# A change to a kernel

A Trainium2 kernel in Tile. Each change is traced through the code before it is run; then its result is given, and at the end why.

## The inputs

From the reference program:

~~~python
D_MODEL = 1024
BATCH = 1
SEQ = 1024
DEPTH = 1
DEC_BATCH = 8
DEC_SEQ = 4
PAST_LEN = 8192
PAGE_SIZE = 128
POOL_WINDOWS = (2, 4, 8, 16)
POOL_GROUPS = len(POOL_WINDOWS)
POOL_WIDTH = D_MODEL
POOL_GROUP_DIM = POOL_WIDTH // POOL_GROUPS
POOL_HIST = max(POOL_WINDOWS) - 1
MLSTM_WIDTH = 2 * D_MODEL
N_HEADS = 4
HEAD_DIM = MLSTM_WIDTH // N_HEADS
CONV_W = 4
PLE_DIM = 256
CHUNK = 128
EPS = 1e-6
F_BIAS_LO = 3.0
F_BIAS_HI = 6.0
SPLIT_SIZES = (POOL_WIDTH, POOL_WIDTH, 2 * MLSTM_WIDTH, MLSTM_WIDTH, MLSTM_WIDTH, MLSTM_WIDTH, 2 * N_HEADS, 2 * D_MODEL)
N_IN = sum(SPLIT_SIZES)
SPLIT_OFFSETS = tuple(int(v) for v in np.cumsum(SPLIT_SIZES)[:-1])
kernel_name = 'hybrid_pool_mlstm_decode_step'
_drawn_inputs = setup_inputs
def setup_inputs(seed: int = 0) -> dict:
    key = jax.random.key(seed)
    ks = jax.random.split(key, 32)
    def nrm(k, shape, s):
        return jax.random.normal(k, shape, jnp.float32) * s
    f_bias = jnp.linspace(F_BIAS_LO, F_BIAS_HI, N_HEADS, dtype=jnp.float32)[None, :] + nrm(ks[21], (DEPTH, N_HEADS), 0.1)
    i_bias = nrm(ks[22], (DEPTH, N_HEADS), 0.1)
    return {
        'x_prompt': nrm(ks[0], (BATCH, SEQ, D_MODEL), 1.0),
        'x_sample': nrm(ks[1], (DEC_BATCH, DEC_SEQ, D_MODEL), 1.0),
        'state_pool': nrm(ks[2], (DEPTH, DEC_BATCH, POOL_HIST, POOL_WIDTH), 1.0),
        'state_conv': nrm(ks[3], (DEPTH, DEC_BATCH, CONV_W - 1, 2 * MLSTM_WIDTH), 1.0),
        'state_mlstm_C': nrm(ks[4], (DEPTH, DEC_BATCH, N_HEADS, HEAD_DIM, HEAD_DIM), HEAD_DIM ** -0.5),
        'state_mlstm_n': nrm(ks[5], (DEPTH, DEC_BATCH, N_HEADS, HEAD_DIM), 0.1),
        'state_mlstm_m': nrm(ks[6], (DEPTH, DEC_BATCH, N_HEADS), 1.0),
        'p_prompt': nrm(ks[7], (DEPTH, BATCH, SEQ, PLE_DIM), 1.0),
        'p_sample': nrm(ks[8], (DEPTH, DEC_BATCH, DEC_SEQ, PLE_DIM), 1.0),
        'norm_w': 1.0 + nrm(ks[9], (DEPTH, D_MODEL), 0.05),
        'w_in': nrm(ks[10], (DEPTH, D_MODEL, N_IN), D_MODEL ** -0.5),
        'b_if': jnp.concatenate([i_bias, f_bias], axis=-1),
        'conv_w': nrm(ks[11], (DEPTH, CONV_W, 2 * MLSTM_WIDTH), CONV_W ** -0.5),
        'conv_b': nrm(ks[12], (DEPTH, 2 * MLSTM_WIDTH), 0.01),
        'pool_w': nrm(ks[13], (DEPTH, POOL_GROUPS, POOL_GROUP_DIM, POOL_GROUP_DIM), POOL_GROUP_DIM ** -0.5),
        'pool_scale': 1.0 + nrm(ks[14], (DEPTH, POOL_WIDTH), 0.05),
        'w_pool_down': nrm(ks[15], (DEPTH, POOL_WIDTH, D_MODEL), POOL_WIDTH ** -0.5),
        'mlstm_norm_w': 1.0 + nrm(ks[16], (DEPTH, MLSTM_WIDTH), 0.05),
        'w_mlstm_down': nrm(ks[17], (DEPTH, MLSTM_WIDTH, D_MODEL), MLSTM_WIDTH ** -0.5),
        'w_out': nrm(ks[18], (DEPTH, D_MODEL, D_MODEL), D_MODEL ** -0.5),
        'w_ple': nrm(ks[19], (DEPTH, PLE_DIM, D_MODEL), PLE_DIM ** -0.5),
        'ple_norm_w': 1.0 + nrm(ks[20], (DEPTH, D_MODEL), 0.05),
        'w_ple_gate': nrm(ks[23], (DEPTH, D_MODEL, D_MODEL), D_MODEL ** -0.5),
        'final_norm_w': 1.0 + nrm(ks[24], (D_MODEL,), 0.05),
    }
def setup_inputs(seed=0):
    import zlib
    import numpy as np
    out = dict(_drawn_inputs(seed))
    spreads = {}
    factors = {'conv_b': 2.695, 'pool_scale': 4.746, 'mlstm_norm_w': 4.308, 'ple_norm_w': 27.224}
    for name, (base, spread) in spreads.items():
        noise = np.random.default_rng([zlib.crc32(name.encode()), seed]).standard_normal(out[name].shape)
        drawn = base * np.exp(spread * noise) if base else spread * noise
        out[name] = __import__('jax').numpy.asarray(drawn.astype(out[name].dtype))
    for name, factor in factors.items():
        out[name] = (out[name] * factor).astype(out[name].dtype)
    return out
~~~

## The kernel

This version passes the check below. Parts that the changes do not touch are left out, as marked.

~~~python
from contextlib import ExitStack
import numpy as np
import concourse.bacc as bacc
import concourse.bass as bass
import concourse.tile as tile
from concourse import bass_utils, mybir
from concourse.masks import make_identity
F32 = mybir.dt.float32
F32R = mybir.dt.float32r
AF = mybir.ActivationFunctionType
ALU = mybir.AluOpType
AX = mybir.AxisListType
PSUM = bass.MemoryType.PSUM
DRAM = bass.MemoryType.DRAM
P = 128
D = 1024
T = 1024
DB, DS = 8, 4
NS = DB * DS
NT = T + NS
H, DH = 4, 512
M = H * DH
KT = D // P
L = 128
NCH = T // L
CW = NT // 3
EPS = 1e-6
NEG = -1e30
BIG = -3e38
PH = 15
PLE = 256
KSC = float(DH) ** -0.5
O_PIN, O_PZ, O_Q, O_K = 0, D, 2 * D, 2 * D + M
O_V = 2 * D + 2 * M
O_O = O_V + M
O_Z = O_O + M
O_IF = O_Z + M
O_GA = O_IF + 2 * H
O_GB = O_GA + D
RATE_A, RATE_S = 1.0, 1.5
XS_POOL = True
class Trunk:
    def __init__(self, ctx, nc, tc, I, O):
        self.ctx, self.nc, self.tc, self.I, self.O = ctx, nc, tc, I, O
        self.n = 0
        self.bg = None
    def pool(self, name, side="left"):
        st = ExitStack()
        kw = dict(reuse_waits="tile")
        p = st.enter_context(self.tc.tile_pool(name=name, bufs=1, side=side, **kw))
        return p, st
    def t(self, pool, shape, tag, dt=F32, bufs=1):
        self.n += 1
        return pool.tile(list(shape), dt, name=f"{tag}_{self.n}", tag=tag, bufs=bufs)
    def mmps(self):
        return self.t(self.ps, [P, 512], "mm", bufs=self.nmm)
    def miscps(self):
        return self.t(self.ps, [P, 512], "misc", bufs=self.nmisc)
    def hi(self, out, in_, scale=None):
        if scale is None:
            self.nc.scalar.activation(out, in_, AF.Copy)
        else:
            self.nc.scalar.activation(out, in_, AF.Identity, scale=scale)
    def lo(self, out, in_, hi, scale=None):
        if scale is None:
            self.nc.vector.tensor_tensor(out=out, in0=in_, in1=hi.bitcast(F32), op=ALU.subtract)
        else:
            self.nc.vector.scalar_tensor_tensor(out=out, in0=in_, scalar=scale, in1=hi.bitcast(F32),
                                                op0=ALU.mult, op1=ALU.subtract)
    def mm3(self, ps, sh, sl, mh, ml, start, stop):
        mm = self.nc.tensor.matmul
        mm(ps, lhsT=sh, rhs=mh, start=start, stop=False)
        mm(ps, lhsT=sh, rhs=ml, start=False, stop=False)
        mm(ps, lhsT=sl, rhs=mh, start=False, stop=stop)
    def rstd(self, pool, ss, n, rows=P):
        nc = self.nc
        ms = self.t(pool, [P, 1], "rs_ms", bufs=3)
        nc.vector.tensor_scalar(out=ms[:rows], in0=ss, scalar1=1.0 / n, scalar2=EPS, op0=ALU.mult, op1=ALU.add)
        r = self.t(pool, [P, 1], "rs_r", bufs=3)
        nc.gpsimd.tensor_tensor(out=r[:rows], in0=ms[:rows], in1=self.mhalf[:rows], op=ALU.pow)
        return r[:rows]
    def load_w(self, ap, n, scale=None):
        nc = self.nc
        kt = ap.shape[0] // P
        out = []
        for k0 in range(0, kt, 4):
            kk = min(4, kt - k0)
            raw = self.t(self.wp, [P, 4, 256], "wraw", bufs=2)
            nc.sync.dma_start(raw[:, :kk, :n], ap[k0 * P:(k0 + kk) * P].rearrange("(k p) n -> p k n", p=P))
            hi = self.t(self.wp, [P, 4, 256], "whi", F32R, bufs=3)
            lo = self.t(self.wp, [P, 4, 256], "wlo", F32R, bufs=3)
            if scale is None:
                self.hi(hi[:, :kk, :n], raw[:, :kk, :n])
                self.lo(lo[:, :kk, :n], raw[:, :kk, :n], hi[:, :kk, :n])
            else:
                for k in range(kk):
                    s = scale[:, k0 + k:k0 + k + 1]
                    self.hi(hi[:, k, :n], raw[:, k, :n], s)
                    self.lo(lo[:, k, :n], raw[:, k, :n], hi[:, k, :n], s)
            for k in range(kk):
                out.append((hi[:, k, :n], lo[:, k, :n], raw[:, k, :n]))
        return out
    def few(self, ps, rows, w):
        kt = len(w)
        for k in range(kt):
            g = slice(32 * (k % 4), 32 * (k % 4) + 32)
            self.nc.tensor.matmul(ps[g, :], lhsT=rows[:, k, :], rhs=w[k][2], start=k < 4, stop=k >= kt - 4)
    def sum4(self, out, ps, pool, groups=4):
        nc = self.nc
        n = out.shape[-1]
        tmp = self.t(pool, [NS, 3, 256], "part")
        for g in range(1, groups):
            nc.scalar.activation(tmp[:, g - 1, :n], ps[32 * g:32 * g + 32, :], AF.Copy)
        nc.vector.tensor_tensor(out=out, in0=ps[0:NS, :], in1=tmp[:, 0, :n], op=ALU.add)
        for g in range(2, groups):
            nc.vector.tensor_tensor(out=out, in0=out, in1=tmp[:, g - 1, :n], op=ALU.add)
    def fm(self, w, f, mov, consume):
        kt = len(w)
        for j in range(3):
            ps = self.mmps()
            for k in range(kt):
                wh, wl = w[k][:2]
                mh, ml = mov[k]
                s = slice(j * CW, (j + 1) * CW)
                self.mm3(ps[:, :CW], wh[:, f * P:(f + 1) * P], wl[:, f * P:(f + 1) * P], mh[:, s], ml[:, s],
                         k == 0, k == kt - 1)
            consume(j, ps)
        if kt == KT:
            self.tick()
    def feed(self, gen, rate):
        self.bg, self.rate, self.acc = gen, rate, 0.0
    def tick(self):
        if self.bg is None:
            return
        self.acc += self.rate
        while self.acc >= 1.0 and self.bg is not None:
            self.acc -= 1.0
            if next(self.bg, None) is None:
                self.bg = None
    def drain(self):
        while self.bg is not None:
            if next(self.bg, None) is None:
                self.bg = None
    def consts(self):
        nc, I = self.nc, self.I
        c = self.cp
        self.ident = self.t(c, [P, P], "ident")
        make_identity(nc, self.ident)
        self.mhalf = self.t(c, [P, 1], "mhalf")
        nc.vector.memset(self.mhalf, -0.5)
        self.ones = self.t(c, [P, 1], "ones")
        nc.vector.memset(self.ones, 1.0)
        self.vc = self.t(c, [P, 72 + P], "vcols")
        self.nw = self.vc[:, 0:8]
    def consts2(self):
        nc, I = self.nc, self.I
        c, vc = self.cp, self.vc
        self.pw = vc[:, 8:16]
        self.pscale, self.mnw = vc[:, 16:24], vc[:, 24:40]
        self.cb = vc[:, 40:72]
        self.cw = vc[:, 72:72 + P].rearrange("p (j f) -> p j f", j=4)
        v1 = self.t(self.ap_, [64, P], "v1")
        for o, n, name in ((8, 8, "ple_norm_w"), (16, 8, "pool_scale"), (24, 16, "mlstm_norm_w"), (40, 32, "conv_b")):
            nc.sync.dma_start(v1[o - 8:o - 8 + n, :], I[name].rearrange("(a b) -> a b", b=P))
        v2 = self.t(self.ap_, [P, P], "v2")
        nc.sync.dma_start(v2, I["conv_w"].rearrange("j (f p) -> (j f) p", p=P))
        ps = self.mmps()
        nc.tensor.transpose(ps[:, 8:72], v1, self.ident[:64, :64])
        nc.tensor.transpose(ps[:, 72:72 + P], v2, self.ident)
        nc.vector.tensor_copy(vc[:, 8:], ps[:, 8:72 + P])
        one = self.t(self.ap_, [P, P], "one")
        nc.gpsimd.memset(one, 1.0)
        tri = self.t(self.ap_, [P, P], "tri")
        nc.gpsimd.affine_select(out=tri, in_=one, pattern=[[1, P]], compare_op=ALU.is_ge, fill=0.0, base=0,
                                channel_multiplier=-1)
        self.cmask = self.t(c, [P, P], "cmask")
        nc.vector.tensor_scalar(out=self.cmask, in0=tri, scalar1=-1.0, scalar2=-NEG, op0=ALU.add, op1=ALU.mult)
        self.bcol = self.t(c, [P, DB], "bcol")
        self.smask = self.t(c, [P, NS], "smask")
        for g in range(4):
            s = slice(32 * g, 32 * g + 32)
            nc.vector.tensor_reduce(out=self.bcol[s, :], in_=self.ident[s, s].rearrange("p (b j) -> p b j", j=DS),
                                    axis=AX.X, op=ALU.add)
            nc.vector.tensor_tensor(out=self.smask[s, :].rearrange("p (b j) -> p b j", j=DS),
                                    in0=tri[s, s].rearrange("p (b j) -> p b j", j=DS),
                                    in1=self.bcol[s, :].unsqueeze(2).to_broadcast([32, DB, DS]), op=ALU.mult)
        nc.vector.tensor_scalar(out=self.smask, in0=self.smask, scalar1=-1.0, scalar2=-NEG, op0=ALU.add, op1=ALU.mult)
        self.brow = self.t(c, [P, DB, NS], "brow")
        nc.gpsimd.memset(self.brow, 0.0)
        for b in range(DB):
            nc.gpsimd.memset(self.brow[:, b, b * DS:(b + 1) * DS], 1.0)
        self.sel = self.t(c, [P, NS], "sel")
        nc.vector.tensor_reduce(out=self.sel, in_=self.ident.rearrange("p (g t) -> p t g", g=4), axis=AX.X,
                                op=ALU.add)
        cnt = self.t(self.ap_, [P, 16], "cnt")
        nc.gpsimd.iota(cnt, pattern=[[1, 16]], base=1, channel_multiplier=0, allow_small_or_imprecise_dtypes=True)
        self.icnt = self.t(c, [P, 16], "icnt")
        nc.vector.reciprocal(self.icnt, cnt)
        self.chist = self.t(c, [P, 32, 24], "chist")
        h1 = self.t(self.ap_, [24, 2 * M], "h1")
        nc.sync.dma_start(h1, I["state_conv"].rearrange("b j f -> (b j) f"))
        for f0 in range(0, 32, 16):
            ps = self.mmps()
            for f in range(16):
                nc.tensor.transpose(ps[:, f * 24:(f + 1) * 24], h1[:, (f0 + f) * P:(f0 + f + 1) * P],
                                    self.ident[:24, :24])
            nc.vector.tensor_copy(self.chist[:, f0:f0 + 16, :], ps[:, :384].rearrange("p (f r) -> p f r", r=24))
    def norm_in(self, between):
        nc, I = self.nc, self.I
        hp = self.hp
        self.hh = self.t(hp, [P, KT, NT], "hh", F32R)
        self.hl = self.t(hp, [P, KT, NT], "hl", F32R)
        self.hs = self.t(hp, [P, KT, NS], "hs")
        self.hmov = [(self.hh[:, k, :], self.hl[:, k, :]) for k in range(KT)]
        v0 = None
        for i0, n in ((0, 3), (3, 3), (6, 3)):
            xs = []
            for i in range(i0, i0 + n):
                rows = P if i < 8 else NS
                x = self.t(self.ap_, [P, D], "x", bufs=6)
                nc.sync.dma_start(x[:rows], I["x_prompt"][i * P:(i + 1) * P, :] if i < 8 else I["x_sample"])
                xs.append((x, rows))
            if v0 is None:
                v0 = self.t(self.ap_, [8, P], "v0")
                nc.sync.dma_start(v0, I["norm_w"].rearrange("(a b) -> a b", b=P))
                ps = self.mmps()
                nc.tensor.transpose(ps[:, :8], v0, self.ident[:8, :8])
                nc.vector.tensor_copy(self.nw, ps[:, :8])
            for i, (x, rows) in enumerate(xs, i0):
                junk = self.t(self.ap_, [P, D], "xj", bufs=2)
                ss = self.t(self.ap_, [P, 1], "xss", bufs=3)
                if i % 3 == 1:
                    nc.vector.scalar_tensor_tensor(out=junk[:rows], in0=x[:rows], scalar=1.0, in1=x[:rows],
                                                   op0=ALU.mult, op1=ALU.mult, accum_out=ss[:rows])
                else:
                    nc.scalar.activation(junk[:rows], x[:rows], AF.Square, accum_out=ss[:rows])
                r = self.rstd(self.ap_, ss[:rows], D, rows)
                eng = nc.gpsimd if XS_POOL else nc.vector
                eng.tensor_scalar(out=x[:rows], in0=x[:rows], scalar1=r, scalar2=None, op0=ALU.mult)
            w = sum(r for _, r in xs)
            for k in range(KT):
                ps = self.mmps()
                for a, (x, rows) in enumerate(xs):
                    nc.tensor.transpose(ps[:, a * P:a * P + rows], x[:rows, k * P:(k + 1) * P],
                                        self.ident[:rows, :rows])
                s = slice(i0 * P, i0 * P + w)
                nw = self.nw[:, k:k + 1]
                self.hi(self.hh[:, k, s], ps[:, :w], nw)
                self.lo(self.hl[:, k, s], ps[:, :w], self.hh[:, k, s], nw)
            if i0 == 0:
                between()
        nc.vector.tensor_tensor(out=self.hs, in0=self.hh[:, :, T:].bitcast(F32), in1=self.hl[:, :, T:].bitcast(F32),
                                op=ALU.add)
    def gates(self):
        nc, I, O = self.nc, self.I, self.O
        a, d, c = self.ap_, self.dp, self.cp
        raw = self.t(a, [P, KT, 8], "gw")
        nc.sync.dma_start(raw, I["w_in"][:, O_IF:O_IF + 8].rearrange("(k p) n -> p k n", p=P))
        wg = self.t(a, [P, KT, P], "gwh", F32R)
        nc.gpsimd.memset(wg.bitcast(F32), 0.0)
        self.hi(wg[:, :, 0:8], raw)
        self.lo(wg[:, :, 32:40], raw, wg[:, :, 0:8])
        g8 = self.t(a, [8, NT], "g8")
        g8l = self.t(a, [8, NT], "g8l")
        for j in range(3):
            s = slice(j * CW, (j + 1) * CW)
            ps = self.mmps()
            for k in range(KT):
                for x in range(2):
                    nc.tensor.matmul(ps[:, :CW], lhsT=wg[:, k], rhs=self.hmov[k][x][:, s], start=k == 0 and x == 0,
                                     stop=k == KT - 1 and x == 1)
            nc.scalar.activation(g8l[:, s], ps[32:40, :CW], AF.Copy)
            nc.vector.tensor_tensor(out=g8[:, s], in0=ps[0:8, :CW], in1=g8l[:, s], op=ALU.add)
        gD = self.t(d, [8, NT], "g8D")
        nc.sync.dma_start(gD, g8)
        yield True
        R, W = H * NCH, L + DS
        gi = self.t(a, [R, W], "gi")
# ... lines 279 to 281 left out
        for x, t_ in ((0, gi), (1, gf)):
# ... lines 283 to 285 left out
            nc.sync.dma_start(bif[:, x:x + 1], I["b_if"][4 * x:4 * x + 4].unsqueeze(1).to_broadcast([4, NCH]))
        nc.sync.dma_start(m0, I["state_mlstm_m"].rearrange("b h -> h b"), allow_slow_non_contiguous=True)
        nc.vector.tensor_scalar(out=gi, in0=gi, scalar1=bif[:, 0:1], scalar2=None, op0=ALU.add)
        nc.vector.tensor_scalar(out=gf, in0=gf, scalar1=bif[:, 1:2], scalar2=None, op0=ALU.add)
# ... lines 290 to 297 left out
        on = self.t(a, [R, W], "gon")
# ... lines 299 to 304 left out
        nc.vector.tensor_tensor_scan(out=m[:, L:], data0=lf[:, L:], data1=gi[:, L:], initial=m0, op0=ALU.add,
                                     op1=ALU.max)
        nc.sync.dma_start(O["new_m_sample"].rearrange("b h -> h b"), m[:, W - 1:W], allow_slow_non_contiguous=True)
        endD = self.t(d, [2, R], "endD")
        nc.sync.dma_start(endD[0].unsqueeze(1), b[:, L - 1:L])
# ... lines 310 to 320 left out
        nc.sync.dma_start(mc, mpD.unsqueeze(1))
        yield True
        nc.vector.scalar_tensor_tensor(out=m[:, :L], in0=b[:, :L], scalar=mc, in1=m[:, :L], op0=ALU.add, op1=ALU.max)
        bm = self.t(a, [R, W], "gbm")
# ... lines 325 to 330 left out
        dec = self.t(a, [R, 2], "gdec")
        for x, s, prev in ((0, slice(0, L), mc), (1, slice(L, W), m0)):
            last = bm[:, s.stop - 1:s.stop]
            nc.scalar.activation(g[:, s], bm[:, s], AF.Exp, bias=prev)
            nc.scalar.activation(w[:, s], av[:, s], AF.Exp, bias=last)
            nc.scalar.activation(dec[:, x:x + 1], last, AF.Exp, bias=prev)
        nc.scalar.activation(e, m, AF.Exp, scale=-1.0)
        bmD = self.t(d, [R, L], "bmD")
# ... lines 339 to 352 left out
        nc.vector.tensor_copy(self.tok, ps[:, :3 * R].rearrange("p (i r) -> p i r", i=3))
        yield True
        self.DD = []
        for h in range(H):
# ... lines 357 to 365 left out
            nc.sync.dma_start(dd.rearrange("c s t -> s c t"), dt)
            self.DD.append(dd)
            yield True
        flat = lambda i: sD[i].rearrange("r t -> (r t)")
        bmb = self.t(a, [P, NS], "bmbs")
        for h in range(H):
# ... lines 372 to 374 left out
        self.emS = self.t(c, [P, 1], "emS")
        nc.sync.dma_start(self.emS, flat(4).unsqueeze(1))
        self.DS = self.t(c, [P, NS], "DS")
        nc.vector.scalar_tensor_tensor(out=self.DS, in0=bmb, scalar=asc, in1=self.smask, op0=ALU.add, op1=ALU.add)
        nc.scalar.activation(self.DS, self.DS, AF.Exp)
        self.gS = self.t(c, [P, 4, NS], "gS")
        self.wS = self.t(c, [P, 4, NS], "wS")
        nc.sync.dma_start(self.gS.rearrange("p h t -> p (h t)"), flat(1).partition_broadcast(P))
        nc.sync.dma_start(self.wS.rearrange("p h t -> p (h t)"), flat(2).partition_broadcast(P))
        self.wcS = self.t(c, [NS, 4], "wcS")
        nc.sync.dma_start(self.wcS, flat(2).rearrange("(h t) -> t h", h=4), allow_slow_non_contiguous=True)
        yield True
    def qk_tile(self, w, f, ft, q_not_k):
        nc = self.nc
        g = self.gp
        h, dt = (ft % 16) // 4, ft % 4
        out = self.t(g, [P, T], "qkout", bufs=2)
        prev = [None]
        wc = lambda j: self.cw[:, j, ft:ft + 1]
        def ev(j, ps):
            z = self.t(g, [P, 3 + CW + 24], "z", bufs=2)
            n = CW if j < 2 else 320
            if j == 0:
                nc.gpsimd.memset(z[:, 0:3], 0.0)
            else:
                nc.gpsimd.tensor_copy(z[:, 0:3], prev[0][:, CW:CW + 3])
            nc.scalar.activation(z[:, 3:3 + n], ps[:, :n], AF.Copy)
            tot = n
            if j == 2:
                zs = z[:, 323:379].rearrange("p (b t) -> p b t", t=7)
                nc.gpsimd.tensor_copy(zs[:, :, 0:3], self.chist[:, ft, :].rearrange("p (b t) -> p b t", t=3))
                nc.scalar.activation(zs[:, :, 3:7], ps[:, 320:CW].rearrange("p (b t) -> p b t", t=DS), AF.Copy)
                tot = 376
                nc.gpsimd.tensor_copy(self.nc27[:, ft, 0:3], z[:, 320:323])
                nc.gpsimd.tensor_copy(self.nc27[:, ft, 3:27].rearrange("p (b t) -> p b t", t=3), zs[:, :, 4:7])
            prev[0] = z
            acc = self.t(g, [P, 376], "acc", bufs=2)
            nc.scalar.activation(acc[:, :tot], z[:, 3:3 + tot], AF.Identity, scale=wc(3), bias=self.cb[:, ft:ft + 1])
            for o in range(3):
                nc.vector.scalar_tensor_tensor(out=acc[:, :tot], in0=z[:, o:o + tot], scalar=wc(o), in1=acc[:, :tot],
                                               op0=ALU.mult, op1=ALU.add)
            sg = self.t(g, [P, 376], "sg", bufs=2)
            nc.scalar.activation(sg[:, :tot], acc[:, :tot], AF.Sigmoid)
            ksc = 1.0 if q_not_k else KSC
            nc.vector.scalar_tensor_tensor(out=out[:, j * CW:j * CW + n], in0=acc[:, :n], scalar=ksc, in1=sg[:, :n],
                                           op0=ALU.mult, op1=ALU.mult)
            if j == 2:
                dst = (self.qs if q_not_k else self.ks)[:, h * 4 + dt, :].rearrange("p (b t) -> p b t", t=DS)
                v = lambda x: x[:, 320:376].rearrange("p (b t) -> p b t", t=7)[:, :, 3:7]
                nc.vector.scalar_tensor_tensor(out=dst, in0=v(acc), scalar=ksc, in1=v(sg), op0=ALU.mult, op1=ALU.mult)
                nc.sync.dma_start(self.qkD[h][:, (0 if q_not_k else 4) + dt, :], out)
        self.fm(w, f, self.hmov, ev)
    def new_conv(self, h, q_not_k):
        nc, O = self.nc, self.O
        f0 = (0 if q_not_k else 16) + h * 4
        ps = self.mmps()
        for f in range(4):
            nc.tensor.transpose(ps[:27, f * P:(f + 1) * P], self.nc27[:, f0 + f, :], self.ident)
        st = self.t(self.gp, [P, 512], "tst", bufs=3)[:27]
        nc.scalar.activation(st, ps[:27, :], AF.Copy)
        s = slice(f0 * P, (f0 + 4) * P)
        nc.sync.dma_start(O["new_conv_prompt"][:, s], st[0:3, :])
        nc.sync.dma_start(O["new_conv_sample"][:, :, s].rearrange("b t f -> (b t) f"), st[3:27, :])
    def tok_group(self, w, kind, h, c0):
        nc = self.nc
        g = self.gp
        def act(st, ps, shape_ps):
            if kind == "v":
                nc.scalar.activation(st, ps, AF.Copy)
            elif kind == "o":
                nc.scalar.activation(st, ps, AF.Sigmoid)
            else:
                nc.scalar.activation(st, ps, AF.Sigmoid)
                nc.vector.tensor_tensor(out=st, in0=ps, in1=st, op=ALU.mult)
# ... lines 449 to 461 left out
        for i in range(0, 8, 2):
            ps = self.mmps()
            for a in range(2):
                for k in range(KT):
                    s = slice((i + a) * P, (i + a + 1) * P)
                    self.mm3(ps[:, a * 256:(a + 1) * 256], self.hh[:, k, s], self.hl[:, k, s], w[k][0], w[k][1],
                             k == 0, k == KT - 1)
            st = self.t(g, [P, 512], "tst", bufs=3)
            act(st, ps, 512)
            nc.sync.dma_start(dst[i * P:(i + 2) * P, c0:c0 + 256].rearrange("(a p) n -> p a n", p=P),
                              st.rearrange("p (a n) -> p a n", a=2))
            if i in (2, 6):
                self.tick()
    def head_gemm(self, h, first=None, then=None):
        I = self.I
        for off, isq in ((O_Q, True), (O_K, False)):
            for g in range(2):
                w = first or self.load_w(I["w_in"][:, off + h * DH + g * 256:off + h * DH + (g + 1) * 256], 256)
                first = None
                for f in range(2):
                    self.qk_tile(w, f, (0 if isq else 16) + h * 4 + g * 2 + f, isq)
                if then is not None:
                    then()
                    then = None
            self.new_conv(h, isq)
        for off, kind in ((O_V, "v"), (O_O, "o"), (O_Z, "z")):
            for g in range(2):
                w = self.load_w(I["w_in"][:, off + h * DH + g * 256:off + h * DH + (g + 1) * 256], 256)
                self.tok_group(w, kind, h, g * 256)
    def attn_setup(self):
        nc = self.nc
        a = self.atp
        self.vhi = [self.t(a, [P, 2, 258], f"vhi{i}", F32R) for i in range(1)]
        self.vlo = [self.t(a, [P, 2, 258], f"vlo{i}", F32R) for i in range(1)]
        for i in range(1):
            nc.gpsimd.memset(self.vhi[i].bitcast(F32), 0.0)
            nc.gpsimd.memset(self.vlo[i].bitcast(F32), 0.0)
            nc.gpsimd.memset(self.vhi[i].bitcast(F32)[:, 0, 256:257], 1.0)
        self.C = self.t(a, [P, 4, 2, 258], "C")
        self.Ch = self.t(a, [P, 4, 2, 258], "Ch", F32R)
        self.Cl = self.t(a, [P, 4, 2, 258], "Cl", F32R)
        nc.gpsimd.memset(self.C, 0.0)
    def attn_step(self, h, c):
        nc, O = self.nc, self.O
# ... lines 506 to 511 left out
        dg = self.t(a, [P, 2, L], "dg", bufs=2)
# ... lines 513 to 534 left out
        num = self.t(self.ps, [P, 2, 512], "num")
        cut = lambda x: ((num[:, 0, :258], x[:, 0, :]), (num[:, 1, :256], x[:, 1, :256]))
        for (o_, mh), (_, ml) in zip(cut(vh), cut(vl)):
            self.mm3(o_, ph, pl, mh, ml, True, c == 0)
        if c:
            qg = self.t(a, [P, 4, L], "t2k", bufs=3)
# ... lines 541 to 556 left out
        for d in range(4):
            for x, n in ((0, 258), (1, 256)):
                kv = self.t(self.ps, [P, 512], "kv", bufs=2)
                self.mm3(kv[:, :n], kh[:, d], kl[:, d], vh[:, x, :n], vl[:, x, :n], True, True)
                if c == 0:
                    nc.vector.tensor_copy(self.C[:, d, x, :n], kv[:, :n])
# ... lines 563 to 586 left out
    def attn(self, h):
        for c in range(NCH):
            self.attn_step(h, c)
            yield True
        self.attn_out(h)
        yield True
    def attn_out(self, h):
        nc, O = self.nc, self.O
        for d in range(4):
            nc.sync.dma_start(O["new_C_prompt"][h, d * P:(d + 1) * P, :].rearrange("p (a n) -> p a n", a=2),
                              self.C[:, d, :, 0:256])
        ps = self.miscps()
        nc.tensor.transpose(ps[:4, :P], self.C[:, :, 0, 256], self.ident)
        st = self.t(self.atp, [4, P], "nst")
        nc.scalar.activation(st, ps[:4, :P], AF.Copy)
        nc.sync.dma_start(O["new_n_prompt"][h].rearrange("(d p) -> d p", p=P), st)
    def sample(self):
        nc, I, O = self.nc, self.I, self.O
# ... lines 605 to 712 left out
    def pool_branch(self):
        nc, I, O = self.nc, self.I, self.O
        a = self.pp
        HW = PH + DS
        UW = PH + 320 + DB * HW
# ... lines 718 to 721 left out
        for g in range(4):
# ... lines 723 to 727 left out
            for f in range(2):
                z = self.t(a, [P, NT], "sz", bufs=2)
                def ev(j, ps, z=z):
                    s = slice(j * CW, (j + 1) * CW)
                    nc.scalar.activation(z[:, s], ps[:, :CW], AF.Sigmoid)
                    nc.vector.tensor_tensor(out=z[:, s], in0=ps[:, :CW], in1=z[:, s], op=ALU.mult)
# ... lines 734 to 737 left out
            for f in range(2):
# ... lines 739 to 742 left out
                prev = [None]
                def ev(j, ps, f=f, ft=ft, ph=ph, pl=pl, prev=prev):
                    u = self.t(a, [P, UW], "u", bufs=2)
                    n = CW if j < 2 else 320
# ... lines 747 to 789 left out
            for f in range(2):
                ft = g * 2 + f
                def ev(j, ps, z=sz[f], ft=ft):
                    s = slice(j * CW, (j + 1) * CW)
                    nc.vector.scalar_tensor_tensor(out=z[:, s], in0=ps[:, :CW], scalar=self.pscale[:, ft:ft + 1],
                                                   in1=z[:, s], op0=ALU.mult, op1=ALU.mult)
# ... lines 796 to 807 left out
    def merge_gates(self, groups):
        nc, I = self.nc, self.I
        for gg in groups:
            x, g = gg // 4, gg % 4
            w = self.load_w(I["w_in"][:, O_GA + gg * 256:O_GA + (gg + 1) * 256], 256)
            for f in range(2):
                z = self.t(self.pp, [P, NT], "sz", bufs=2)
                def ev(j, ps, z=z):
                    s = slice(j * CW, (j + 1) * CW)
                    nc.scalar.activation(z[:, s], ps[:, :CW], AF.Sigmoid)
                self.fm(w, f, self.hmov, ev)
                nc.sync.dma_start(self.sgD[x][g * 2 + f], z)
    def split(self, raw, slot, n=NT):
        pool = self.mpA if slot == "A" else self.mpB
        hi = self.t(pool, [P, NT], "mvh" + slot, F32R, bufs=4)
        lo = self.t(pool, [P, NT], "mvl" + slot, F32R, bufs=4)
        self.hi(hi[:, :n], raw[:, :n])
        self.lo(lo[:, :n], raw[:, :n], hi[:, :n])
        return hi, lo
    def hc_tiles(self, pool, k0, slot, tag="draw"):
        out = []
        for k in range(k0, k0 + 4):
            raw = self.t(pool, [P, NT], tag, bufs=2)
            self.nc.sync.dma_start(raw[:, :T], self.hcD[k // 4][:, k % 4, :])
            out.append(self.split(raw, slot, T))
        return out
    def hc_sample(self, tiles, k0):
        for k, (hi, lo) in enumerate(tiles, k0):
            raw = self.hcS[:, k // 4, k % 4, :]
            self.hi(hi[:, T:], raw)
            self.lo(lo[:, T:], raw, hi[:, T:])
    def downs(self, first):
        nc, I = self.nc, self.I
        e = self.ep
# ... lines 842 to 844 left out
        for half in range(2):
# ... lines 846 to 851 left out
            for g in range(4):
                w = self.load_w(I["w_mlstm_down"][half * D:(half + 1) * D, g * 256:(g + 1) * 256], 256,
                                scale=self.mnw[:, half * 8:half * 8 + 8])
                for f in range(2):
                    ft = g * 2 + f
                    sb = None
                    if half:
                        sb = self.t(e, [P, NT], "sg", bufs=2)
                        nc.sync.dma_start(sb, self.sgD[1][ft])
                    def ev(j, ps, ft=ft, half=half, sb=sb):
                        s = slice(j * CW, (j + 1) * CW)
                        if half == 0:
                            nc.scalar.activation(bm[ft][:, s], ps[:, :CW], AF.Copy)
                            return
                        nc.vector.tensor_tensor(out=bm[ft][:, s], in0=ps[:, :CW], in1=bm[ft][:, s], op=ALU.add)
                        nc.vector.tensor_tensor(out=bm[ft][:, s], in0=bm[ft][:, s], in1=sb[:, s], op=ALU.mult)
                    self.fm(w, f, mov, ev)
        mov = []
# ... lines 870 to 875 left out
        for g in range(4):
            w = self.load_w(I["w_pool_down"][:, g * 256:(g + 1) * 256], 256)
            for f in range(2):
                ft = g * 2 + f
                sa = self.t(e, [P, NT], "sg", bufs=2)
                nc.sync.dma_start(sa, self.sgD[0][ft])
                def ev(j, ps, ft=ft, sa=sa):
                    s = slice(j * CW, (j + 1) * CW)
                    nc.vector.tensor_tensor(out=sa[:, s], in0=ps[:, :CW], in1=sa[:, s], op=ALU.mult)
                    nc.vector.tensor_tensor(out=bm[ft][:, s], in0=bm[ft][:, s], in1=sa[:, s], op=ALU.add)
# ... lines 886 to 889 left out
        nc, I, O = self.nc, self.I, self.O
# ... lines 891 to 932 left out
    def square(self, i, g):
        nc, f = self.nc, self.fp
        n = P if i < 8 else NS
        junk = self.t(f, [P, 256], "junk")
        nc.scalar.activation(junk[:n], self.x2[i][:n, g * 256:(g + 1) * 256], AF.Square,
                             accum_out=self.ss[:n, i, g:g + 1])
    def rows_rstd(self, i):
        nc, f = self.nc, self.fp
        n = P if i < 8 else NS
        ss = self.t(f, [P, 1], "ss", bufs=3)
        nc.vector.tensor_reduce(out=ss[:n], in_=self.ss[:n, i, :], axis=AX.X, op=ALU.add)
        return self.rstd(f, ss[:n], D, n)
    def norm_t(self, i, pool):
# ... lines 946 to 953 left out
        else:
            xh, xl = self.t(pool, [P, KT, NS], "xns"), None
        for k0 in range(0, KT, 4):
            ps = self.miscps()
            for k in range(4):
                nc.tensor.transpose(ps[:, k * P:k * P + n], xn[:n, (k0 + k) * P:(k0 + k + 1) * P], self.ident[:n, :n])
            v = ps.rearrange("p (k r) -> p k r", k=4)[:, :, :n]
            if i == 8:
                nc.vector.tensor_tensor(out=xh[:, k0:k0 + 4, :], in0=v,
                                        in1=self.pw[:, k0:k0 + 4].unsqueeze(2).to_broadcast([P, 4, NS]), op=ALU.mult)
                continue
            self.hi(xh[:, k0:k0 + 4, :n], v)
            self.lo(xl[:, k0:k0 + 4, :n], v, xh[:, k0:k0 + 4, :n])
        return xh, xl
    def tail_ple(self):
        nc, I, O = self.nc, self.I, self.O
# ... lines 970 to 975 left out
        for i in range(3, 8):
            self.xn.append(self.norm_t(i, l))
        for g in range(4):
            c = slice(g * 256, (g + 1) * 256)
            w = self.load_w(I["w_ple_gate"][:, c], 256, scale=self.pw)
            wp = None
            for i in [8] + list(range(8)):
# ... lines 983 to 986 left out
                if i < 8:
                    cols = slice(i * P, (i + 1) * P)
                    xh, xl = self.xn[i]
                    for k in range(2):
                        self.mm3(ps[:, 256:], self.peh[:, k, cols], self.pel[:, k, cols], wp[k][0], wp[k][1], k == 0,
                                 k == 1)
                    for k in range(KT):
                        self.mm3(ps[:, :256], xh[:, k], xl[:, k], w[k][0], w[k][1], k == 0, k == KT - 1)
                    nc.scalar.activation(sg, ps[:, :256], AF.Sigmoid)
                    nc.vector.tensor_tensor(out=sg, in0=ps[:, 256:], in1=sg, op=ALU.mult)
                else:
                    d = self.t(f, [NS, 256], "dlt")
                    self.few(ps[:, :256], xs, w)
                    wp = self.load_w(I["w_ple"][:, c], 256)
                    self.few(ps[:, 256:], self.pes, wp)
                    self.sum4(d, ps[:, :256], f)
# ... lines 1003 to 1014 left out
    def run(self):
        ctx, tc = self.ctx, self.tc
        def psum(name, mm, misc):
            st = ExitStack()
            self.nmm, self.nmisc = mm, misc
            self.ps = st.enter_context(tc.tile_pool(name=name, bufs=1, space=PSUM, reuse_waits="tile"))
            return st
        _ps = psum("psA", 7, 1)
        self.dp = ctx.enter_context(tc.tile_pool(name="dram", bufs=1, space=DRAM))
        d = self.dp
        self.qkD = [self.t(d, [P, 8, T], f"qkD{h}") for h in range(H)]
        self.vD = [self.t(d, [T, DH], f"vD{h}") for h in range(H)]
        self.oD = [self.t(d, [T, DH], f"oD{h}") for h in range(H)]
        self.zD = [self.t(d, [T, DH], f"zD{h}") for h in range(H)]
        self.hcD = [self.t(d, [P, 4, T], f"hcD{h}") for h in range(H)]
        self.vSD = self.t(d, [H, NS, DH], "vSD")
        self.oSD = self.t(d, [H, NS, DH], "oSD")
        self.zSD = self.t(d, [H, NS, DH], "zSD")
        self.actD = [self.t(d, [P, NT], f"actD{k}") for k in range(KT)]
        self.sgD = [[self.t(d, [P, NT], f"sgD{x}{k}") for k in range(KT)] for x in range(2)]
        self.cp, _c = self.pool("const")
        self.wp, _w = self.pool("weights")
        self.hp, _h = self.pool("hT", "right")
        self.ap_, _a = self.pool("start", "right")
        self.consts()
        first = []
        self.norm_in(lambda: first.append(self.load_w(self.I["w_in"][:, O_Q:O_Q + 256], 256)))
        self.consts2()
        _a.close()
        self.ap_, _a = self.pool("gates", "right")
        self.gp, _g = self.pool("gemm")
        self.qs = self.t(self.cp, [P, 16, NS], "qs")
        self.ks = self.t(self.cp, [P, 16, NS], "ks")
        self.hcS = self.t(self.cp, [P, H, 4, NS], "hcS")
        self.nc27 = self.t(self.cp, [P, 32, 27], "nc27")
        gates = self.gates()
        def then():
            next(gates)
            self.feed(gates, 0.5)
        for h in range(H):
            if h == 0:
                self.head_gemm(h, first[0], then)
            else:
                self.head_gemm(h)
            self.drain()
            if h == 0:
                _ps.close()
                _ps = psum("ps", 3, 1)
                _a.close()
                self.atp, _at = self.pool("attn", "right")
                self.attn_setup()
            self.feed(self.attn(h), 0.45)
        _g.close()
        self.pp, _p = self.pool("gates2")
        _s = []
        last = self.bg
        def rest():
            yield from last
            _at.close()
            self.sp, st = self.pool("sample", "right")
            _s.append(st)
            self.rate = RATE_S
            yield from self.sample()
        self.feed(rest(), RATE_A)
        self.merge_gates(range(5))
        _p.close()
        self.pp, _p = self.pool("poolb")
        self.pool_branch()
        _p.close()
        self.mpA, _ma = self.pool("movA")
        self.pp, _p = self.pool("gates3")
        self.merge_gates(range(5, 7))
        first = self.hc_tiles(self.pp, 0, "A", "sz")
        self.merge_gates(range(7, 8))
        self.drain()
        _s[0].close()
        _p.close()
        _h.close()
        _ps.close()
        _ps = psum("psD", 6, 2)
        self.mpB, _mb = self.pool("movB", "right")
        self.ep, _e = self.pool("downs")
        self.downs(first)
        _e.close()
        _ma.close()
        self.fp, _f = self.pool("tail")
        self.tail_out()
        _mb.close()
        self.lp, _l = self.pool("last", "right")
        self.tail_ple()
        for st in (_l, _f, _w, _c, _ps):
            st.close()
INS = dict(x_prompt=(T, D), x_sample=(NS, D), state_pool=(DB, PH, D), state_conv=(DB, 3, 2 * M),
           state_mlstm_C=(DB, H, DH, DH), state_mlstm_n=(DB, H, DH), state_mlstm_m=(DB, H), p_prompt=(T, PLE),
           p_sample=(NS, PLE), norm_w=(D,), w_in=(D, O_GB + D), b_if=(2 * H,), conv_w=(4, 2 * M), conv_b=(2 * M,),
           pool_w=(4, 256, 256), pool_scale=(D,), w_pool_down=(D, D), mlstm_norm_w=(M,), w_mlstm_down=(M, D),
           w_out=(D, D), w_ple=(PLE, D), ple_norm_w=(D,), w_ple_gate=(D, D), final_norm_w=(D,))
OUTS = dict(y_prompt=((T, D), (1, T, D)), y_sample=((NS, D), (DB, DS, D)),
            new_pool_prompt=((PH, D), (1, 1, PH, D)), new_pool_sample=((DB, PH, D), (1, DB, PH, D)),
            new_conv_prompt=((3, 2 * M), (1, 1, 3, 2 * M)), new_conv_sample=((DB, 3, 2 * M), (1, DB, 3, 2 * M)),
            new_C_prompt=((H, DH, DH), (1, 1, H, DH, DH)), new_C_sample=((DB, H, DH, DH), (1, DB, H, DH, DH)),
            new_n_prompt=((H, DH), (1, 1, H, DH)), new_n_sample=((DB, H, DH), (1, DB, H, DH)),
            new_m_prompt=((H,), (1, 1, H)), new_m_sample=((DB, H), (1, DB, H)))
def kernel(**inputs):
    nc = bacc.Bacc("TRN2", target_bir_lowering=False, num_devices=1)
    I = {k: nc.dram_tensor(k, s, F32, kind="ExternalInput").ap() for k, s in INS.items()}
    O = {k: nc.dram_tensor(k, s, F32, kind="ExternalOutput").ap() for k, (s, _) in OUTS.items()}
    with tile.TileContext(nc, schedule_with_timeline_sim=True) as tc, ExitStack() as ctx:
        Trunk(ctx, nc, tc, I, O).run()
    arrays = {k: np.ascontiguousarray(np.asarray(inputs[k]).reshape(s)) for k, s in INS.items()}
    res = bass_utils.run_bass_kernel_spmd(nc, [arrays], core_ids=[0]).results[0]
    return tuple(np.asarray(res[k]).reshape(s) for k, (_, s) in OUTS.items())
~~~

## The check

Each version is built for the chip and then run in the instruction-level simulator with its race detector on. The run must end, and the outputs must be finite and agree with the reference within bounds. A version can fail by a data race, a semaphore race, a deadlock, NaN or inf, wrong values, a read of memory that it has not written, or a refusal by the build. The simulator fills memory that was never written with NaN and refuses most reads of bytes that still belong to an earlier tile. Tile gives a tile its slot at its first write; tiles of one tag take their slots in the order in which the code first writes them, while other ready work may be reordered; a deadlock over slots is found when the kernel is built.

## Change 1, to the kernel above

~~~diff
--- before.py
+++ after.py
@@ -38,7 +38,6 @@
 O_GA = O_IF + 2 * H
 O_GB = O_GA + D
 RATE_A, RATE_S = 1.0, 1.5
-XS_POOL = True
 class Trunk:
     def __init__(self, ctx, nc, tc, I, O):
         self.ctx, self.nc, self.tc, self.I, self.O = ctx, nc, tc, I, O
@@ -114,9 +113,9 @@
         nc.vector.tensor_tensor(out=out, in0=ps[0:NS, :], in1=tmp[:, 0, :n], op=ALU.add)
         for g in range(2, groups):
             nc.vector.tensor_tensor(out=out, in0=out, in1=tmp[:, g - 1, :n], op=ALU.add)
-    def fm(self, w, f, mov, consume):
+    def fm(self, w, f, mov, consume, chunks=range(3)):
         kt = len(w)
-        for j in range(3):
+        for j in chunks:
             ps = self.mmps()
             for k in range(kt):
                 wh, wl = w[k][:2]
@@ -125,8 +124,8 @@
                 self.mm3(ps[:, :CW], wh[:, f * P:(f + 1) * P], wl[:, f * P:(f + 1) * P], mh[:, s], ml[:, s],
                          k == 0, k == kt - 1)
             consume(j, ps)
-        if kt == KT:
-            self.tick()
+            if kt == KT and j == 2:
+                self.tick()
     def feed(self, gen, rate):
         self.bg, self.rate, self.acc = gen, rate, 0.0
     def tick(self):
@@ -152,9 +151,9 @@
         nc.vector.memset(self.ones, 1.0)
         self.vc = self.t(c, [P, 72 + P], "vcols")
         self.nw = self.vc[:, 0:8]
-    def consts2(self):
+    def columns(self):
         nc, I = self.nc, self.I
-        c, vc = self.cp, self.vc
+        vc = self.vc
         self.pw = vc[:, 8:16]
         self.pscale, self.mnw = vc[:, 16:24], vc[:, 24:40]
         self.cb = vc[:, 40:72]
@@ -168,6 +167,8 @@
         nc.tensor.transpose(ps[:, 8:72], v1, self.ident[:64, :64])
         nc.tensor.transpose(ps[:, 72:72 + P], v2, self.ident)
         nc.vector.tensor_copy(vc[:, 8:], ps[:, 8:72 + P])
+    def masks(self):
+        nc, c = self.nc, self.cp
         one = self.t(self.ap_, [P, P], "one")
         nc.gpsimd.memset(one, 1.0)
         tri = self.t(self.ap_, [P, P], "tri")
@@ -196,6 +197,8 @@
         nc.gpsimd.iota(cnt, pattern=[[1, 16]], base=1, channel_multiplier=0, allow_small_or_imprecise_dtypes=True)
         self.icnt = self.t(c, [P, 16], "icnt")
         nc.vector.reciprocal(self.icnt, cnt)
+    def histories(self):
+        nc, I, c = self.nc, self.I, self.cp
         self.chist = self.t(c, [P, 32, 24], "chist")
         h1 = self.t(self.ap_, [24, 2 * M], "h1")
         nc.sync.dma_start(h1, I["state_conv"].rearrange("b j f -> (b j) f"))
@@ -205,7 +208,7 @@
                 nc.tensor.transpose(ps[:, f * 24:(f + 1) * 24], h1[:, (f0 + f) * P:(f0 + f + 1) * P],
                                     self.ident[:24, :24])
             nc.vector.tensor_copy(self.chist[:, f0:f0 + 16, :], ps[:, :384].rearrange("p (f r) -> p f r", r=24))
-    def norm_in(self, between):
+    def norm_in(self):
         nc, I = self.nc, self.I
         hp = self.hp
         self.hh = self.t(hp, [P, KT, NT], "hh", F32R)
@@ -235,8 +238,7 @@
                 else:
                     nc.scalar.activation(junk[:rows], x[:rows], AF.Square, accum_out=ss[:rows])
                 r = self.rstd(self.ap_, ss[:rows], D, rows)
-                eng = nc.gpsimd if XS_POOL else nc.vector
-                eng.tensor_scalar(out=x[:rows], in0=x[:rows], scalar1=r, scalar2=None, op0=ALU.mult)
+                nc.vector.tensor_scalar(out=x[:rows], in0=x[:rows], scalar1=r, scalar2=None, op0=ALU.mult)
             w = sum(r for _, r in xs)
             for k in range(KT):
                 ps = self.mmps()
@@ -248,7 +250,13 @@
                 self.hi(self.hh[:, k, s], ps[:, :w], nw)
                 self.lo(self.hl[:, k, s], ps[:, :w], self.hh[:, k, s], nw)
             if i0 == 0:
-                between()
+                w0 = self.load_w(I["w_in"][:, O_Q:O_Q + 256], 256)
+                self.columns()
+                ev = [self.qk_tile(f, True) for f in range(2)]
+            if i0 == 3:
+                self.histories()
+            for f in range(2):
+                self.fm(w0, f, self.hmov, ev[f], [i0 // 3])
         nc.vector.tensor_tensor(out=self.hs, in0=self.hh[:, :, T:].bitcast(F32), in1=self.hl[:, :, T:].bitcast(F32),
                                 op=ALU.add)
     def gates(self):
@@ -384,7 +392,7 @@
         self.wcS = self.t(c, [NS, 4], "wcS")
         nc.sync.dma_start(self.wcS, flat(2).rearrange("(h t) -> t h", h=4), allow_slow_non_contiguous=True)
         yield True
-    def qk_tile(self, w, f, ft, q_not_k):
+    def qk_tile(self, ft, q_not_k):
         nc = self.nc
         g = self.gp
         h, dt = (ft % 16) // 4, ft % 4
@@ -423,7 +431,7 @@
                 v = lambda x: x[:, 320:376].rearrange("p (b t) -> p b t", t=7)[:, :, 3:7]
                 nc.vector.scalar_tensor_tensor(out=dst, in0=v(acc), scalar=ksc, in1=v(sg), op0=ALU.mult, op1=ALU.mult)
                 nc.sync.dma_start(self.qkD[h][:, (0 if q_not_k else 4) + dt, :], out)
-        self.fm(w, f, self.hmov, ev)
+        return ev
     def new_conv(self, h, q_not_k):
         nc, O = self.nc, self.O
         f0 = (0 if q_not_k else 16) + h * 4
@@ -472,17 +480,17 @@
                               st.rearrange("p (a n) -> p a n", a=2))
             if i in (2, 6):
                 self.tick()
-    def head_gemm(self, h, first=None, then=None):
+    def head_gemm(self, h, then=None):
         I = self.I
         for off, isq in ((O_Q, True), (O_K, False)):
             for g in range(2):
-                w = first or self.load_w(I["w_in"][:, off + h * DH + g * 256:off + h * DH + (g + 1) * 256], 256)
-                first = None
-                for f in range(2):
-                    self.qk_tile(w, f, (0 if isq else 16) + h * 4 + g * 2 + f, isq)
                 if then is not None:
                     then()
                     then = None
+                    continue
+                w = self.load_w(I["w_in"][:, off + h * DH + g * 256:off + h * DH + (g + 1) * 256], 256)
+                for f in range(2):
+                    self.fm(w, f, self.hmov, self.qk_tile((0 if isq else 16) + h * 4 + g * 2 + f, isq))
             self.new_conv(h, isq)
         for off, kind in ((O_V, "v"), (O_O, "o"), (O_Z, "z")):
             for g in range(2):
@@ -1036,24 +1044,23 @@
         self.wp, _w = self.pool("weights")
         self.hp, _h = self.pool("hT", "right")
         self.ap_, _a = self.pool("start", "right")
-        self.consts()
-        first = []
-        self.norm_in(lambda: first.append(self.load_w(self.I["w_in"][:, O_Q:O_Q + 256], 256)))
-        self.consts2()
-        _a.close()
-        self.ap_, _a = self.pool("gates", "right")
         self.gp, _g = self.pool("gemm")
         self.qs = self.t(self.cp, [P, 16, NS], "qs")
         self.ks = self.t(self.cp, [P, 16, NS], "ks")
         self.hcS = self.t(self.cp, [P, H, 4, NS], "hcS")
         self.nc27 = self.t(self.cp, [P, 32, 27], "nc27")
+        self.consts()
+        self.norm_in()
+        self.masks()
+        _a.close()
+        self.ap_, _a = self.pool("gates", "right")
         gates = self.gates()
         def then():
             next(gates)
             self.feed(gates, 0.5)
         for h in range(H):
             if h == 0:
-                self.head_gemm(h, first[0], then)
+                self.head_gemm(h, then)
             else:
                 self.head_gemm(h)
             self.drain()
~~~

### Trace

1. The hunks in order.
 - `XS_POOL` is deleted.
 - `fm` gains `chunks=range(3)`, and its tick moves inside the loop under `kt == KT and j == 2`.
 - `consts2` splits into `columns` (vc[:, 8:], v1, v2, one "mm" bank), `masks` (one, tri, cmask, bcol, smask, brow, sel, icnt) and `histories` (chist, h1).
 - `norm_in` loses `between`. The x scaling is fixed on the vector engine.
 - In group i0=0 it calls `load_w`, `columns` and two `qk_tile` calls. In group i0=3 it calls `histories`. Each group ends with `fm(..., ev[f], [i0 // 3])` for f = 0, 1.
 - `qk_tile(ft, q_not_k)` now returns `ev` instead of calling `fm`. Its tags are qkout, z, acc and sg, each with bufs=2.
 - `head_gemm` skips Q group 0 of head 0 with `continue` after `then()`.
 - `run` opens "gemm" and allocates qs, ks, hcS, nc27 before `consts`, while "start" is still open.

2. Are the columns of each chunk written before they are read? CW = 1056/3 = 352. Group i0=0 writes columns 0..383, and chunk 0 reads 0..351. Group i0=3 writes 384..767, and chunk 1 reads 352..703. Group i0=6 has w = 128+128+32 = 288 and writes 768..1055; chunk 2 reads 704..1055. Every read follows its writes in code, and Tile draws the dependency.

3. Names and sources. `ev` reads `self.cw` and `self.cb`, set in `columns` before the first `fm`. `self.chist` is read only at j == 2 and is written by `histories` in group 3. `self.nc27` and `self.qs` are allocated in `run` before `norm_in`, and `self.gp` exists by then. `self.ident` comes from `consts`, also earlier. `columns` writes vc[:, 8:200] and `norm_in` writes vc[:, 0:8], which are disjoint. The names hold.

4. The `x` scaling on vector: SBUF operands and a [P,1] scalar `r`, a legal form. It was already the other branch of the old selection.

5. Space, with "start" and "gemm" open together, in bytes per partition. Const: ident 512, vcols 800, cmask 512, bcol 32, smask 128, brow 1024, sel 128, icnt 64, chist 3072, qs+ks+hcS 6144, nc27 3456, ms 1024, mhalf and ones 64, and about 1.8 KB for the gate tiles, near 18,800. Weights: 8192 + 12288 + 12288 = 32,768. hT: 33792 + 33792 + 1024 = 68,608. Start: x 24576, xj 8192, five of 512, cnt 64, h1 16384, near 52,000. Gemm, printed part: qkout 8192, z 3032, acc 3008, sg 3008, tst 6144 = 23,384. The sum is near 195,600 against about 212,800 (the Trainium skill's SBUF page gives about 208 KiB usable). About 17 KB is left for the gemm tiles in the omitted part of `tok_group`; that part is left out, and no refusal can be rested on it.

6. Weights. `w0` holds two tiles each of whi and wlo out of 3 slots across all of `norm_in`. No other `load_w` runs until `head_gemm`. Its first takes the third slot, and its second takes one that w0 frees after chunk 2 of f=1. w0 waits on nothing in `head_gemm`, so this makes no cycle.

7. The tag "qkout": ev[0] and ev[1] each own one `out`, both live from group 0 to group 6. With bufs=2 both slots are full. The third `out` is first written in `head_gemm`, after both have been stored to `qkD`. It closes with `nc.sync.dma_start(self.qkD[h]...)` at j == 2 of each.

8. The tag "z", run by hand. Before the change the order was f=0: chunks 0, 1, 2, then f=1: chunks 0, 1, 2. Chunk 1 read its neighbour chunk 0, and chunk 2 took chunk 0's slot while reading chunk 1, so two slots sufficed. Now the first writes come in this order:
 - z(f0,c0): group 0, `memset(z[:, 0:3], 0.0)`, slot 0.
 - z(f1,c0): group 0, same line, slot 1.
 - z(f0,c1): group 3, `nc.gpsimd.tensor_copy(z[:, 0:3], prev[0][:, CW:CW + 3])`, needs a slot.

9. Can z(f0,c1) get slot 0? Its holder z(f0,c0) is `prev[0]` of ev[0]. The release of z(f0,c0) depends on all its accessors, and the last is this very `tensor_copy`, which reads columns 352..354 of it. The copy cannot run until its destination has a slot, and the slot is not freed until the copy has run.

10. Can it get slot 1? The holder z(f1,c0) is `prev[0]` of ev[1]. Its last reader is the `tensor_copy` that first writes z(f1,c1). That tile comes after z(f0,c1) in the tag's order, so its copy waits behind the one already stuck. Even if it came earlier, it would need a slot itself while holding slot 1.

11. Does reordering help? The other early writer of z(f0,c1) is `nc.scalar.activation(z[:, 3:3 + n], ps[:, :n], AF.Copy)`. It reads only PSUM, but it also needs the tile to have a slot, and both slots stay held by tiles whose final readers have not run. Making it the first write changes nothing. Each closure has its own `prev`, so both chains really hold a tile: four tiles form two interleaved chains over two slots, and three are needed at once. No line raises `bufs=2`, which the diff leaves alone.

12. The tags acc and sg: each tile is used only inside one `ev` call, so interleaving leaves them as before. PSUM: "mm" has 7 slots, and each chunk's bank is drained by its own `ev`. `histories` and `columns` take banks that their copies drain. No second cycle appears.

13. The rest. `then()` runs `next(gates)` after `norm_in` and `masks`, so hmov is whole. `new_conv(0, True)` reads nc27 tiles 0..3, of which 0 and 1 come from `norm_in` and 2 and 3 from the g=1 pass. The tick in `fm` fires once per tile with `bg` None during `norm_in`, so the rate is unchanged later. Right-side pools still close in order: "start" over "hT".

14. Weighing. Names, coverage, weights, qkout and PSUM hold, and the printed space total fits. The single fault is the circular wait on the two "z" slots at the second group of `norm_in`. It is present on every schedule and is found when the kernel is built, ahead of any numeric outcome. The forecast is a deadlock over slots.

Verdict before the run: it deadlocks (chance of passing: 3 in 100).

### Result

The version deadlocked.

~~~text
DeadlockException: Deadlock detected!
Tile z_131_461 (needed by I-462, InstTensorCopy from kernel.py::408) is waiting for a slot of tag 'z' of pool 'gemm' (bufs=2); all of that tag's slots are held by z_100_308, z_96_272.
Tile wraw_282_1351 (needed by I-1352, InstDMACopy from kernel.py::88) is waiting for a slot of tag 'wraw' of pool 'weights' (bufs=2); all of that tag's slots are held by wraw_237_1073, wraw_279_1345.
Tile whi_238_1075 (needed by I-1077, InstActivation from kernel.py::60) is waiting for a slot of tag 'whi' of pool 'weights' (bufs=3); all of that tag's slots are held by whi_187_777, whi_190_783, whi_235_1069.
Tile mm_206_903 (needed by I-904, InstMatmult from kernel.py::71) is waiting for a slot of tag 'mm' of pool 'psA' (bufs=7); all of that tag's slots are held by mm_130_436, mm_134_472, mm_161_586, mm_165_628, mm_193_788, mm_197_824, mm_201_860.
Tile dg_617_4242 (needed by I-4243, InstDMACopy from kernel.py::521) is waiting for a slot of tag 'dg' of pool 'attn' (bufs=2); all of that tag's slots are held by dg_492_3502, dg_554_3861.
If the tiles on a line above must be live at the same time, raise bufs= for their tag or give some of them another tag.
  line 1129, in kernel: with tile.TileContext(nc, schedule_with_timeline_sim=True) as tc, ExitStack() as ctx:
~~~

## Trying a fix

Steps 8 to 10 found this: `z_131_461` is f=0's second chunk, blocked at I-462 by `z_96_272` and `z_100_308`, which carry the two interleaved chains. A repair must carry three columns per chain outside `z`; a small tile does so more cheaply than a third `z`.

~~~diff
--- before.py
+++ after.py
@@ -398,5 +398,5 @@
         h, dt = (ft % 16) // 4, ft % 4
         out = self.t(g, [P, T], "qkout", bufs=2)
-        prev = [None]
+        tail = self.t(g, [P, 3], "ztail", bufs=2)
         wc = lambda j: self.cw[:, j, ft:ft + 1]
         def ev(j, ps):
@@ -406,6 +406,8 @@
                 nc.gpsimd.memset(z[:, 0:3], 0.0)
             else:
-                nc.gpsimd.tensor_copy(z[:, 0:3], prev[0][:, CW:CW + 3])
+                nc.gpsimd.tensor_copy(z[:, 0:3], tail)
             nc.scalar.activation(z[:, 3:3 + n], ps[:, :n], AF.Copy)
+            if j < 2:
+                nc.gpsimd.tensor_copy(tail, z[:, CW:CW + 3])
             tot = n
             if j == 2:
@@ -416,5 +418,4 @@
                 nc.gpsimd.tensor_copy(self.nc27[:, ft, 0:3], z[:, 320:323])
                 nc.gpsimd.tensor_copy(self.nc27[:, ft, 3:27].rearrange("p (b t) -> p b t", t=3), zs[:, :, 4:7])
-            prev[0] = z
             acc = self.t(g, [P, 376], "acc", bufs=2)
             nc.scalar.activation(acc[:, :tot], z[:, 3:3 + tot], AF.Identity, scale=wc(3), bias=self.cb[:, ft:ft + 1])
~~~

Every use of a `z` now lies inside its own `ev` call, so two slots rotate freely. Each `ztail` holds columns 352..354 and is read before its next overwrite, with two tails live and two slots; the third waits only for finished chains. The tails add 64 bytes per partition against 1516 for a third `z`. The remaining risk is space while "start" and "gemm" are both open, since part of "gemm" is left out. Chance of passing: 88 in 100.

The patched version was refused by the build.

~~~text
ValueError: Not enough space for pool "attn" with 62.5625 kb per partition, max_allocated=0 in MemoryType.SB. There was 62.53125 kb per partition left
  Pool allocated at kernel.py:49
  line 1131, in kernel: Trunk(ctx, nc, tc, I, O).run()
  line 1114, in run: st.close()
~~~

### A second try, on top of the first

The patch fell short on space; the build refused it before showing whether the deadlock is gone. Pool "attn" wants 62.5625 KB with 62.53125 KB left, a lack of 0.03125 KB, or 32 bytes. The first patch set this off: `ztail` holds 12 bytes padded to 32, twice, so "gemm", still open beside "attn", grew by 64 bytes. Without it 62.59375 KB would be left, 32 bytes more than needed. One shared 32-byte tile would leave exactly zero, so a repair should carry the columns in memory already allocated. `self.nc27[:, ft, 0:3]` fits: it is allocated before `norm_in`, is separate for each `ft`, and gets its final value only at j == 2, before `new_conv` reads it.

~~~diff
--- before.py
+++ after.py
@@ -398,5 +398,5 @@
         h, dt = (ft % 16) // 4, ft % 4
         out = self.t(g, [P, T], "qkout", bufs=2)
-        tail = self.t(g, [P, 3], "ztail", bufs=2)
+        tail = self.nc27[:, ft, 0:3]
         wc = lambda j: self.cw[:, j, ft:ft + 1]
         def ev(j, ps):
~~~

No tile is added, so "attn" should find 62.59375 KB for its 62.5625, as in the failing version, which reached the scheduler. Each `z` still ends inside its own `ev`, so the circular wait is gone. At j == 2 `z[:, 0:3]` reads the carry before the existing copy writes columns 320..322 of the last `z` over it. The risk is a later fault that the deadlock hid, such as a second slot cycle; nothing printed points to one. Chance of passing: 91 in 100.

The patched version passed the check.

The pass confirms that carrying the columns outside `z` removes the circular wait, within the space available; the patched version was not run on a chip. It cures the fault and keeps the interleaving, at the price of two small copies per `qk_tile`. The first forecast put the risk at "start" and "gemm"; the refusal came at "attn". Its "must" was too strict: a third slot for `z` would also break the circular wait, since one chain's next tile could then be written and its kept tile freed. But its "1516 for a third `z`" is 1536 once padded, too much beside "attn", where 32 bytes were free.

## Why change 1 failed

The case turns on the slot rule, borne out by the deadlock message and the pass: a slot is given at a tile's first write and freed only after its last use. A tile kept across `ev` calls therefore counts against its tag for every open chain. Before the change all three chunks of one f ran before the next f, so only one chain was open and `bufs=2` sufficed.

The first patch brought a second fault, of space. Pools that are open together share one partition budget, and every tile in SBUF is padded to a multiple of 32 bytes, so a 12-byte tile in two slots costs 64. The columns of `nc27` were already allocated and are free until j == 2, so the carry needs no new space.

On a chip. The build stops while the instructions are being ordered, so no program exists and nothing reaches a chip.

The trace in hindsight. The forecast was right, by the real cause. Steps 8 to 11 decided it, and they hold: two chains each keep a z, and the third z's first copy is also a holder's last read. The recounts of 68,608 bytes for hT and coverage to columns 383, 767 and 1055 agree. The 23,384 bytes of step 5 for the printed gemm tags leave out padding: two `z` tiles take 3,072 bytes, not 3,032, so those tags take 23,424.

Step 5 rested partly on left-out lines and weighed only the time when "start" and "gemm" are open. The tighter place for the first patch was "attn", which opens while "gemm" is still open. Change 1 itself fits there, with 32 bytes to spare. The patched version keeps "start" and "gemm" open together and builds, and it keeps the step 6 and step 7 arrangements of w0 and qkout, so neither is a cycle of its own.

To carry over. When a loop over chunks is interleaved across several closures that each keep a tile from the previous call, count the kept tiles plus the one being written against the tag's `bufs`, and check whether the new tile's write is also the last read of a holder. Before adding a tile as the cure, count its padded slots against every pool that is open with it, those opened later included.
